# A change to a kernel

A Trainium2 kernel in Tile. Each change is traced through the code before it is run; then its result is given, and at the end why.

## The inputs

From the reference program:

~~~python
D_MODEL = 1024
BATCH = 1
SEQ = 256
DEPTH = 2
D_MIX = D_MODEL
POOL_WIDTH = D_MIX // 4
POOL_WINDOWS = (2, 4, 8, 16)
POOL_GROUP_DIM = POOL_WIDTH // len(POOL_WINDOWS)
NSA_WIDTH = D_MIX - POOL_WIDTH
N_Q_HEADS = 8
HEAD_DIM = NSA_WIDTH // N_Q_HEADS
N_KV_GROUPS = 2
HEADS_PER_GROUP = N_Q_HEADS // N_KV_GROUPS
KV_WIDTH = N_KV_GROUPS * HEAD_DIM
N_BRANCHES = 3
CMP_STRIDE = 16
CMP_BLOCK = 2 * CMP_STRIDE
SLC_BLOCK = 64
N_SELECT = 16
WINDOW = 512
Q_BLOCK = 128
D_FF = 2816
D_IN = POOL_WIDTH + NSA_WIDTH + 6 * KV_WIDTH + N_BRANCHES * N_Q_HEADS
ALPHA = (2.0 * DEPTH) ** 0.25
BETA = (8.0 * DEPTH) ** -0.25
LN_EPS = 1e-5
NEG_BIG = -1e30
SEL_BIG = 1e30
GRID_W = 64
CTX_LEN = 256
HEAD_DIM_2 = 64
A_Q_HEADS = 8
A_KV_HEADS = 2
B_HEADS = 4
B_KEY_DIM = 128
B_VAL_DIM = 128
HGRN_CHUNK = 32
C_HEADS = 16
NA_ROWS = 8
NA_COLS = 16
CONV_W = 3
ROPE_THETA = 10000.0
EPS = 1e-6
ATTN_SCALE = HEAD_DIM_2 ** -0.5
HGRN_SCALE = B_KEY_DIM ** -0.5
N_EVEN = (DEPTH + 1) // 2
def setup_inputs(seed=0):
    out = dict(first_inputs(seed))
    for name, value in second_inputs(seed + 1).items():
        if name != "x":
            out[name + "_2"] = value
    return out
def setup_inputs(seed=0):
    import zlib
    import numpy as np
    out = dict(_drawn_inputs(seed))
    spreads = {}
    factors = {'pool_scale': 8.0,
     'cmp_pos_k': 57.01,
     'cmp_pos_v': 8.0,
     'even_q_norm_2': 6.966,
     'even_k_norm_2': 8.0,
     'odd_rpb_2': 8.0,
     'ffn_conv_b_2': 4.206}
    for name, (base, spread) in spreads.items():
        noise = np.random.default_rng([zlib.crc32(name.encode()), seed]).standard_normal(out[name].shape)
        drawn = base * np.exp(spread * noise) if base else spread * noise
        out[name] = jnp.asarray(drawn.astype(out[name].dtype))
    for name, factor in factors.items():
        out[name] = (out[name] * factor).astype(out[name].dtype)
    return out
~~~

## The kernel

This version passes the check below. Parts that the changes do not touch are left out, as marked.

~~~python
import math
from contextlib import ExitStack
import numpy as np
import concourse.bass as bass
from concourse import mybir
F32 = mybir.dt.float32
F32R = mybir.dt.float32r
I32 = mybir.dt.int32
U8 = mybir.dt.uint8
AF = mybir.ActivationFunctionType
OP = mybir.AluOpType
AX = mybir.AxisListType
D = 1024
S = 256
FF = 2816
NF = FF // 128
JOBS = ((1, 2, 1, 1), (1, 2, 1, 4))
HSTEP = 2
UORDER = (0, 1, 2, 3, 4, 5, 10, 11, 12, 6, 7, 8, 9)
ALPHA = 4.0 ** 0.25
NEG = -1e30
RS_S = 13.340035430855922
RS_Q = ((-4.2429540123997, 5.2677255700648296), (-0.9036901085629149, 1.707548576012267))
class Kern:
    def __init__(self, tc, aps):
        self.tc, self.nc, self.a = tc, tc.nc, aps
        self.n = 0
        self.fence, self.nsplit = None, 0
    def uid(self, s):
        self.n += 1
        return f"{s}_{self.n}"
    def pool(self, name, bufs=1, psum=False, **kw):
        if psum:
            kw = dict(space=bass.MemoryType.PSUM)
        return self.tc.tile_pool(name=self.uid(name), bufs=bufs, reuse_waits="tile", **kw)
    def t(self, pool, shape, tag, dt=F32, bufs=None):
        kw = {} if bufs is None else dict(bufs=bufs)
        return pool.tile(list(shape), dt, tag=tag, name=self.uid(tag), **kw)
    def acc(self):
        return self.t(self.psum, [128, 512], "acc", bufs=4)
    def mm(self):
        return self.t(self.psum, [128, 512], "mm", bufs=self.nmm)
    def xb(self):
        return self.t(self.psum, [128, 512], "xb", bufs=4 - self.nmm)
    def act(self, out, in_, func=AF.Copy, **kw):
        return self.nc.scalar.activation(out, in_, func, **kw)
    def tt(self, out, a, b, op):
        return self.nc.vector.tensor_tensor(out, a, b, op=op)
    def ts(self, out, a, s1, s2, op0, op1=None):
        if op1 is None:
            self.nc.vector.tensor_scalar(out, a, s1, None, op0=op0)
        else:
            self.nc.vector.tensor_scalar(out, a, s1, s2, op0=op0, op1=op1)
    def stt(self, out, a, s, b, op0, op1, **kw):
        return self.nc.vector.scalar_tensor_tensor(out, a, s, b, op0=op0, op1=op1, **kw)
    def mmul(self, out, l, r, start, stop):
        self.nc.tensor.matmul(out, l, r, start=start, stop=stop)
    def tr(self, out, in_):
        p = in_.shape[0]
        self.nc.tensor.transpose(out, in_, self.ident[:p, :p])
    def rsqrt(self, x, n, scale, eps, pool=False):
        sm = self.small
        v, y, a, p, q = (self.t(sm, [128, n], f"rs{c}{n}") for c in "vyapq")
# ... lines 64 to 84 left out
        return y
    def split(self, src, n):
        raw = self.t(self.wp, [128, 1024], "wraw", bufs=4)
        self.nc.sync.dma_start(raw[:, :n], src)
        hi = self.t(self.wp, [128, 1024], "whi", F32R, bufs=self.wbufs)
        lo = self.t(self.wp, [128, 1024], "wlo", F32R, bufs=self.wbufs)
        with ExitStack() as es:
            if self.fence and self.nsplit > 0:
                for i in self.fence:
                    es.enter_context(self.after(i))
                if self.nsplit == 3:
                    self.fence = None
            self.nsplit += 1
            self.act(hi[:, :n], raw[:, :n])
            self.tt(lo[:, :n], raw[:, :n], hi[:, :n].bitcast(F32), OP.subtract)
        return hi, lo
    def after(self, i):
        return self.tc.issue_after(i.ins)
    def set_fence(self, ins):
        self.fence, self.nsplit = ins, 0
    def form_a(self, out, hi, lo, xh, xl, m, c0, c1):
        K = 8
        for k in range(K):
            wh, wl = hi[:, k * m:(k + 1) * m], lo[:, k * m:(k + 1) * m]
            self.mmul(out, wh, xh[:, k, c0:c1], k == 0, False)
            self.mmul(out, wh, xl[:, k, c0:c1], False, False)
            self.mmul(out, wl, xh[:, k, c0:c1], False, k == K - 1)
    def form_b(self, out, xh, xl, wh, wl, start, stop):
        self.mmul(out, xh, wh, start, False)
        self.mmul(out, xl, wh, False, False)
        self.mmul(out, xh, wl, False, stop)
    def hilo(self, hi, lo, src):
        return self.act(hi, src), self.tt(lo, src, hi.bitcast(F32), OP.subtract)
    def setup(self, cst):
# ... lines 119 to 123 left out
        def cut(*shape):
            nonlocal o
            n = int(np.prod(shape))
            v = c[:, o:o + n]
            o += n
            if len(shape) == 2:
                v = v.rearrange("p (a b) -> p a b", a=shape[0])
            return v
# ... lines 132 to 146 left out
    def setup_late(self):
        nc, a = self.nc, self.a
        self.late()
        nc.sync.dma_start(self.cols, a["cols"])
        with self.pool("hm") as hp:
            hm = self.t(hp, [128, 7, 128], "hm")
            nc.sync.dma_start(hm, a["hmask"])
            nc.vector.tensor_copy(self.hmask, hm)
    def col(self, name, i=0, n=1, p=128):
        o = self.coff[name] + i
        return self.cols[:p, o:o + n]
    def bcast_row(self, tile, name, off, n):
        src = self.a[name][off:off + n].partition_broadcast(128)
        self.nc.sync.dma_start(tile, src)
    def to_xt(self, src, xh, xl, t, scale=None, bias=None):
        for kk in range(2):
            ps = self.mm().rearrange("p (k t) -> p k t", k=4)
            for k in range(4):
                j = kk * 4 + k
                if isinstance(src, list):
                    w = src[0].shape[1]
                    self.tr(ps[:, k, :], src[j * 128 // w][:, j * 128 % w:j * 128 % w + 128])
                else:
                    self.tr(ps[:, k, :], src[:, j * 128:(j + 1) * 128])
            ts_ = slice(t * 128, (t + 1) * 128)
            if scale is None:
                last = self.hilo(xh[:, kk * 4:kk * 4 + 4, ts_], xl[:, kk * 4:kk * 4 + 4, ts_], ps)
            else:
                for k in range(0, 4, 2):
                    j = kk * 4 + k
                    xf = self.t(self.tmp, [128, 2, 128], "xf", bufs=4)
                    self.ts(xf[:, 0, :], ps[:, k, :], scale[:, j:j + 1], bias[:, j:j + 1], OP.mult, OP.add)
                    self.act(xf[:, 1, :], ps[:, k + 1, :], AF.Identity, scale=scale[:, j + 1:j + 2],
                             bias=bias[:, j + 1:j + 2])
                    last = self.hilo(xh[:, j:j + 2, ts_], xl[:, j:j + 2, ts_], xf)
        return last
    def ln(self, ys, c, xa, xh, xl, vec, alpha):
        nc = self.nc
        for t in range(2):
# ... lines 186 to 195 left out
            for i in range(4):
                x = xa[:, t, i * 256:(i + 1) * 256]
                if i % 2 == 0:
                    self.ts(x, x, mv[:, 0:1], rs, OP.subtract, OP.mult)
                else:
                    self.act(x, x, AF.Identity, scale=rs, bias=nb)
        if xh is not None:
            for t in range(2):
                last = self.to_xt(xa[:, t, :], xh, xl, t, self.col("ln_g", vec * 8, 8), self.col("ln_b", vec * 8, 8))
            self.set_fence(last)
            self.lnlast = last[1]
        for j in self.jobs:
            self.ctx_unit(j)
        def resid():
            gb, bb = (self.t(self.tmp, [128, 1024], "xn", bufs=2) for _ in range(2))
            self.bcast_row(gb, "ln_rows", vec * 2048, 1024)
            self.bcast_row(bb, "ln_rows", vec * 2048 + 1024, 1024)
            for t in range(2):
                self.stt(xa[:, t, :], xa[:, t, :], alpha, gb, OP.mult, OP.mult)
                self.stt(xa[:, t, :], bb, alpha, xa[:, t, :], OP.mult, OP.add)
        return resid
    def xt_tiles(self, pool, n):
        return (self.t(pool, [128, 8, n], "xh", F32R), self.t(pool, [128, 8, n], "xl", F32R))
    def down(self, src, nk, hfun, jobs=0):
        ys = [[self.acc() for _ in range(2)] for _ in range(2)]
        TAIL = self.wbufs - 1
        tail = []
        def go(k, w, h, t, ns=(0, 1)):
            for n in ns:
                sl = slice(n * 512, (n + 1) * 512)
                ts_ = slice(t * 128, (t + 1) * 128)
                self.form_b(ys[t][n], h[0][:, ts_], h[1][:, ts_], w[0][:, sl], w[1][:, sl], k == 0, k == nk - 1)
        for j in range(nk // 2):
            raw = src[j]
            for i in range(2):
                k = 2 * j + i
                w = self.split(raw[:, i * 1024:(i + 1) * 1024], 1024)
                h = hfun(k)
                if nk == NF and self.side is not None and k < nk - 4:
                    with self.after(h[2]):
                        next(self.side, None)
                if k < nk - TAIL:
                    go(k, w, h, 0)
                    go(k, w, h, 1)
                else:
                    tail.append((k, w, h))
        for t in range(2):
            for n in range(2):
                for k, w, h in tail:
                    go(k, w, h, t, (n,))
        self.jobs = [self.ctx_prep() for _ in range(jobs)]
        return ys
    def hsplit(self, h, n, bufs=5):
        hi = self.t(self.fp, [128, n], "hhi", F32R, bufs=bufs)
        lo = self.t(self.fp, [128, n], "hlo", F32R, bufs=bufs)
        return hi, lo, self.hilo(hi, lo, h)[1]
# ... lines 252 to 274 left out
        for which, src in ((0, kc), (1, vc)):
# ... lines 276 to 316 left out
    def hybrid(self, l, xh, xl, yh, yl, resid):
        nc, a = self.nc, self.a
        with self.pool("mix") as mp, ExitStack() as es:
# ... lines 320 to 330 left out
            gt = self.t(mp, [128, 2, 24], "gt")
            def proj(j, dst, scale=1.0, ps=None):
                raw = a["hyb_a"][l, j]
                ps = self.mm() if ps is None else ps()
                for i in range(2):
                    hi, lo = self.split(raw[:, i * 768:(i + 1) * 768], 768)
                    self.form_a(ps[:96, i * 256:(i + 1) * 256], hi, lo, xh, xl, 96, 0, 256)
                    if j > 1:
                        next(cmp, None)
                    if i == 0:
                        yield
                self.act(dst[:96], ps[:96].rearrange("p (a b) -> p a b", a=2), scale=scale)
                yield
            def run(*gs):
                for g in gs:
                    for _ in g:
                        pass
            def qproj(g, **kw):
                for j in range(2):
                    yield from proj(4 + g * 2 + j, qs[g][:, 2 * j:2 * j + 2, :], 96 ** -0.5, **kw)
# ... lines 351 to 384 left out
    def nsa(self, g, q, ks, kw, vt, kcmp, vblk, gv, yh, yl, mp, fill, jobs):
# ... lines 386 to 405 left out
        for t in range(2):
            L = 128 * (t + 1)
# ... lines 408 to 459 left out
        raw = self.a["hyb_u"][l]
        ps = self.mm()
# ... lines 462 to 482 left out
        for p0, tl, src in ((0, 0, s2[:, 0]), (64, 0, s4[:, 0]), (0, 1, s8), (64, 1, s16)):
            self.tt(w[p0:p0 + 64, tl, :], src[p0:p0 + 64, 16:], self.icnt[p0:p0 + 64, tl, :], OP.mult)
        self.tt(w, w, u[:, :, 16:], OP.subtract)
        ps = self.acc()
        yp = self.t(mp, [128, 2, 256], "yp")
# ... lines 488 to 498 left out
            def resid():
                self.setup_late()
                self.ts(xa, xa, ALPHA, None, OP.mult)
# ... lines 502 to 533 left out
        def load(l, n):
            if l < 2 and (l, n) not in raws:
                raws[l, n] = self.t(mp, [128, 1024], "mraw", bufs=2)
                nc.sync.dma_start(raws[l, n], a["w_mod"][l, n])
# ... lines 538 to 562 left out
    def mod_finish(self, cst):
        mc = self.modc
        for l in range(2):
            for s in range(2):
                nn = 16 if (l == 1 and s == 1) else 48
                o = 16 if (l == 0 and s == 1) else 0
                self.tt(mc[:, l, s, o:nn], mc[:, l, s, o:nn], self.col("b_mod", l * 48 + o, nn - o), OP.add)
        for l in range(2):
            for s in range(2):
                for j in range(2):
                    if (l, s, j) in ((1, 1, 1), (0, 1, 0)):
                        continue
                    self.stt(self.pre[:, l, s, j, :], mc[:, l, s, 8 + 24 * j:16 + 24 * j], 1.0,
                             self.col("norm_pre", (l * 2 + j) * 8, 8), OP.add, OP.mult)
        self.gw = self.t(cst, [128, 2, 2, 2, 8], "gwc")
        for l in range(2):
            for s in range(2 - l):
                for j in range(2):
                    self.tt(self.gw[:, l, s, j, :], mc[:, l, s, 16 + 24 * j:24 + 24 * j],
                            self.col("norm_post", (l * 2 + j) * 8, 8), OP.mult)
    def grow(self, pool, l, s, j):
        g = self.t(pool, [128, 1024], f"grow{s}")
        for kk in range(2):
            ps = self.mm()
            for k in range(4):
                c = self.gw[:, l, s, j, kk * 4 + k:kk * 4 + k + 1]
                self.nc.tensor.transpose(ps[:, k * 128:(k + 1) * 128], c.to_broadcast([128, 128]), self.ident)
            self.act(g[:, kk * 512:(kk + 1) * 512], ps)
        return g
    def pre_norm(self, x, xn, t, l, s, j, xh, xl):
        v = self.t(self.small, [128, 1], "pnv")
        self.act(xn, x, AF.Square, accum_out=v)
        r = self.rsqrt(v, 1, 1.0 / 1024, 1e-6)
        self.act(xn[:, :512], x[:, :512], scale=r)
        self.ts(xn[:, 512:], x[:, 512:], r, None, OP.mult)
        return self.to_xt(xn, xh, xl, t, self.pre[:, l, s, j, :], self.modc[:, l, s, 24 * j:24 * j + 8])
    def pre_norms(self, X, ts, l, j, xh, xl):
        for t in ts:
            xn = self.t(self.tmp, [128, 1024], "xn", bufs=2)
            self.set_fence(self.pre_norm(X[:, t, :], xn, t, l, 0 if t < 2 else 1, j, xh, xl))
    def post_half(self, n, y, g, tmp, v):
        sl = slice(n * 512, (n + 1) * 512)
        self.act(tmp[:, sl], y, AF.Square, accum_out=v[:, n:n + 1])
        self.tt(tmp[:, sl], y, g[:, sl], OP.mult)
    def post_norm(self, X, t, tmp, v):
        w = self.t(self.small, [128, 1], "qnw")
        self.tt(w, v[:, 0:1], v[:, 1:2], OP.add)
        r = self.rsqrt(w, 1, 1.0 / 1024, 1e-6)
        self.stt(X[:, t, :], tmp, r, X[:, t, :], OP.mult, OP.add)
    def post2(self, X, ys, g, yp):
        for t in range(2):
            tmp = self.t(self.tmp, [128, 1024], "xn", bufs=2)
            v = self.t(self.small, [128, 2], "qnv")
            for n in range(2):
                self.post_half(n, ys[t][n], g, tmp, v)
            self.post_norm(X, t, tmp, v)
    def down4(self, X, src, nk, hfun, gs, yp, ntail):
        yt = self.t(yp, [128, 4, 1024], "y4")
        v = self.t(yp, [128, 4, 2], "v4")
        def go(k, w, h, t, ys):
            ts_ = slice(t * 128, (t + 1) * 128)
            self.form_b(ys[t], h[0][:, ts_], h[1][:, ts_], w[0], w[1], k == 0, k == nk - 1)
        for n in range(2):
            ys = [self.acc() for _ in range(4)]
            tail = []
            k = 0
            while k < nk:
                c = min(4, nk - k)
                raw = src[n][:, k * 512:(k + c) * 512]
                for i in range(0, c, 2):
                    w = self.split(raw[:, i * 512:(i + 2) * 512], 1024)
                    for q in range(2):
                        kk = k + i + q
                        h = hfun(kk)
                        wq = [x[:, q * 512:(q + 1) * 512] for x in w]
                        if n == 1 and kk >= nk - ntail:
                            tail.append((kk, wq, h))
                        else:
                            for t in range(4):
                                go(kk, wq, h, t, ys)
                k += c
            for t in range(4):
                for kk, wq, h in tail:
                    go(kk, wq, h, t, ys)
                self.post_half(n, ys[t], gs[t // 2], yt[:, t, :], v[:, t, :])
                if n == 1:
                    self.post_norm(X, t, yt[:, t, :], v[:, t, :])
    def conv_up(self, l, nt, xh, xl, h, fp):
        ns = nt // 256
        a = self.a
        cw = lambda tap, i: self.col("conv_w", (l * 3 + tap) * 44 + i)
        for f in range(NF):
            raw = a["ffn_up"][l, f]
            us = []
            for j in range(2):
                hi, lo = self.split(raw[:, j * 1024:(j + 1) * 1024], 1024)
                ps = self.mm()
                self.form_a(ps[:, :nt], hi, lo, xh, xl, 128, 0, nt)
                i = j * 22 + f
                u = self.t(fp, [128, nt], f"cu{j}", bufs=2)
                self.act(u, ps[:, :nt], AF.Identity, scale=cw(1, i), bias=self.col("conv_b", l * 44 + i))
                uv = u.rearrange("p (s t) -> p s t", s=ns)
                pv = ps[:, :nt].rearrange("p (s t) -> p s t", s=ns)
                self.stt(uv[:, :, 1:], pv[:, :, :255], cw(0, i), uv[:, :, 1:], OP.mult, OP.add)
                self.stt(uv[:, :, :255], pv[:, :, 1:], cw(2, i), uv[:, :, :255], OP.mult, OP.add)
                us.append(u)
            th = self.t(fp, [128, nt], "cth", bufs=2)
            self.act(th, us[1], AF.Tanh, scale=0.5)
            self.stt(th, th, 1.0, us[1], OP.add, OP.mult)
            self.stt(h[:, f, :], th, 0.5, us[0], OP.mult, OP.mult)
    def unit_w(self, u):
        return [self.split(self.a["even_u"][u][:, i * 1024:(i + 1) * 1024], 1024) for i in range(2)]
    def unit(self, u, xh, xl, dst, ws=None):
        ws = self.unit_w(u) if ws is None else ws
        ps = self.xb()
        for i in range(2):
            hi, lo = ws[i]
            if u < 6:
                self.form_a(ps[:, i * 256:(i + 1) * 256], hi, lo, xh, xl, 128, 0, 256)
                continue
            for kk in range(4):
                k = i * 4 + kk
                w = slice(kk * 256, (kk + 1) * 256)
                for t in range(2):
                    ts_ = slice(t * 128, (t + 1) * 128)
                    self.form_b(ps[:, t * 256:(t + 1) * 256], xh[:, k, ts_], xl[:, k, ts_], hi[:, w], lo[:, w],
                                k == 0 and t == 0, k == 7 and t == 1)
        pv = ps.rearrange("p (a b) -> p a b", a=2)
        if u >= 6:
            self.act(dst, pv)
        elif u >= 2:
            self.act(dst, pv, AF.Tanh, scale=0.5)
            self.ts(dst, dst, 0.5, 0.5, OP.mult, OP.add)
        else:
            th = self.t(self.tmp, [128, 2, 256], "uth")
            self.act(th, pv, AF.Tanh, scale=0.5)
            self.stt(dst, th, 1.0, pv, OP.add, OP.mult)
    def unit_dst(self, u, q, F, pb, pa, T):
        tt, ts_ = slice(2 * T, 2 * T + 2), slice(T * 256, (T + 1) * 256)
        if u < 6:
            d, j = divmod(u, 2)
            hs = slice(2 * j, 2 * j + 2)
            return q[:, hs, ts_] if d == 0 else F[:, d - 1, T, hs, :]
        if u < 10:
            return pb[:, tt, (u - 6) * 256:(u - 5) * 256]
        return pa[:, tt, (u - 10) * 256:(u - 9) * 256]
    def ctx_prep(self):
        u = self.nunit
        self.nunit += 1
        return u, self.unit_w(u)
    def ctx_unit(self, job=None):
        u, ws = self.ctx_prep() if job is None else job
        d = self.t(self.cxp, [128, 2, 256], "ud")
        self.unit(u, *self.cx, d, ws)
        self.nc.sync.dma_start(self.spill[u], d)
    def even(self, X):
        nc, a = self.nc, self.a
        with self.pool("ep") as eb:
            pb = self.t(eb, [128, 4, 1024], "ptokb")
            pa = self.t(eb, [128, 4, 768], "ptoka")
            self.even_mix(X, pa, pb)
            with self.pool("po") as yp:
                xh, xl = self.xt_tiles(yp, 512)
                for t in (2, 3, 0, 1):
                    self.to_xt([pa[:, t, :512], pb[:, t, 512:]], xh, xl, t)
                gs = [self.grow(yp, 0, s, 0) for s in range(2)]
                self.down4(X, a["even_o"], 8, lambda k: (xh[:, k, :], xl[:, k, :]), gs, yp, 6)
    def even_mix(self, X, pa, pb):
        nc, a = self.nc, self.a
        with self.pool("ev") as ep, self.pool("hg") as hp, ExitStack() as es:
            q = self.t(ep, [128, 4, 512], "hq")
            F = self.t(ep, [128, 2, 2, 4, 256], "hf")
            with self.pool("xt") as xp:
                xh, xl = self.xt_tiles(xp, 256)
                self.pre_norms(X, range(2), 0, 0, xh, xl)
                while self.nunit < 13:
                    self.ctx_unit()
                for u in range(13):
                    nc.sync.dma_start(self.unit_dst(u, q, F, pb, pa, 1), self.spill[u])
                self.cxs.close()
                ap = es.enter_context(self.pool("ap", side="right"))
                hg = self.hgrn(X, q, F, pb, hp)
                at = self.attn_tiles(ap)
                pc = self.attn_prep(pa, (2, 3), *at, ap)
                pl = self.attn_prep(pa, (0, 1), *at, ap)
                for u in UORDER:
                    self.unit(u, xh, xl, self.unit_dst(u, q, F, pb, pa, 0))
                    for _ in range(HSTEP):
                        next(hg, None)
                    next(pc, None)
                    if u in UORDER[-4:]:
                        next(pl, None)
            for _ in pc:
                pass
            with self.pool("aa") as ap:
                hs = self.attn_heads(pa, pl, *at[1:], ap)
                for _ in hs:
                    next(hg, None)
                for _ in hg:
                    pass
        nc.sync.dma_start(X[:, 2:4, :], a["ctx"])
    def proj_b(self, src, w, nn, dst, xh, xl):
        for n in range(nn):
            ps = [self.acc() for _ in range(4)]
            for j in range(2):
                raw = src[n][:, j * 4 * w:(j + 1) * 4 * w]
                for i in range(2):
                    hi, lo = self.split(raw[:, i * 2 * w:(i + 1) * 2 * w], 2 * w)
                    for kk in range(2):
                        kx = j * 4 + i * 2 + kk
                        for t in range(4):
                            ts_ = slice(t * 128, (t + 1) * 128)
                            self.form_b(ps[t][:, :w], xh[:, kx, ts_], xl[:, kx, ts_], hi[:, kk * w:(kk + 1) * w],
                                        lo[:, kk * w:(kk + 1) * w], kx == 0, kx == 7)
            for t in range(4):
                self.act(dst[:, t, n * w:(n + 1) * w], ps[t][:, :w])
    def attn_tiles(self, ep):
        wr = self.t(ep, [128, 640], "qkw")
        self.bcast_row(wr, "qk_norm", 0, 640)
        return wr, self.t(ep, [128, 4, 512], "qT"), self.t(ep, [128, 512], "kT")
    def attn_prep(self, pt, ts, wr, qT, kT, ep):
        nc = self.nc
        e = nc.gpsimd
        kps = self.acc()
        for i, t in enumerate(ts):
            jk = self.t(ep, [128, 640], "rope")
# ... lines 789 to 818 left out
        nc.vector.tensor_copy(kT[:, ts[0] * 128:(ts[1] + 1) * 128], kps[:, :256])
    def attn_heads(self, pt, prep, qT, kT, ep):
        nc = self.nc
        for t in (2, 3, 0, 1):
# ... lines 823 to 839 left out
    def softmax_pv(self, ep, sp, nk, l, o, vfun):
        m = self.t(ep, [128, 1], "am", bufs=6)
        self.nc.vector.tensor_reduce(m, sp, axis=AX.X, op=OP.max, negate=True)
        P = self.t(ep, [128, 512], "aP", bufs=3)
        self.act(P[:, :nk * 128], sp, AF.Exp, bias=m, accum_out=l)
        self.pv(ep, P, nk, o, vfun)
    def pv(self, ep, P, nk, o, vfun):
        pp = self.acc()
        for kk in range(nk):
            self.tr(pp[:, kk * 128:(kk + 1) * 128], P[:, kk * 128:(kk + 1) * 128])
        pT = self.t(ep, [128, 512], "apT", bufs=3)
        self.act(pT[:, :nk * 128], pp[:, :nk * 128])
        for kk in range(nk):
            self.mmul(o, pT[:, kk * 128:(kk + 1) * 128], vfun(kk), kk == 0, kk == nk - 1)
    def hgrn(self, X, q, F, pb, ep):
# ... lines 855 to 860 left out
        kk = X[:, 2:4, :].rearrange("p d (h t) -> p d h t", h=4)
        PR = (slice(0, 2), slice(2, 4))
        def pick(v, off, *dims):
            return bass.AP(v.tensor, v.offset + off, [v.ap[0]] + [list(x) for x in dims])
        for st in (1, 0):
            T0 = st * 256
            sl = slice(T0, T0 + 256)
            A = self.t(ep, [128, 4, 2, 256], "hA")
# ... lines 869 to 871 left out
            def diag_view(ap, j, p):
                return ap[:, PR[p], j * 384:j * 384 + 128]
# ... lines 874 to 946 left out
            for j in range(2):
                t = st * 2 + j
                o = self.mm()
                for h in range(4):
                    oh = o[:, h * 128:(h + 1) * 128]
                    for sj in range(2):
                        self.mmul(oh, A[:, h, sj, j * 128:(j + 1) * 128],
                                  pb[:, st * 2 + sj, h * 128:(h + 1) * 128], sj == 0, st == 1 and sj == 1)
                    if st == 0:
                        for d in range(2):
# ... lines 957 to 961 left out
                r = self.rsqrt(v, 4, 1.0 / 128, 1e-6)
                bg = pb[:, t, 512:]
                y = self.t(ep, [128, 512], "hy")
                yv = y.rearrange("p (h d) -> p h d", h=4)
                self.tt(yv, o.rearrange("p (h d) -> p h d", h=4), r[:, :, None].to_broadcast([128, 4, 128]), OP.mult)
                self.stt(yv, yv, 0.5, ow[:, None, :].to_broadcast([128, 4, 128]), OP.mult, OP.mult)
                jk = self.t(ep, [128, 512], "hkT", bufs=2)
                self.act(jk, bg, AF.Tanh, scale=0.5)
                self.stt(jk, jk, 1.0, bg, OP.add, OP.mult)
                self.tt(bg, y, jk, OP.mult)
                yield
    def odd(self, X, ytok):
        nc, a = self.nc, self.a
        with self.pool("od") as ep:
            xh, xl = self.xt_tiles(ep, 512)
            self.pre_norms(X, range(4), 1, 0, xh, xl)
            vt = self.t(ep, [128, 4, 1024], "ovt")
            self.proj_b(a["odd_v"], 512, 2, vt, xh, xl)
            for hg in range(2):
                os = lss = None
                for j in range(hg * 4, hg * 4 + 4):
                    kT = self.t(ep, [128, 512], "okT", bufs=3)
                    qT = self.t(ep, [128, 256], "oqT", bufs=3)
                    raw = a["odd_a"][j]
                    for i in range(2):
                        hi, lo = self.split(raw[:, i * 1024:(i + 1) * 1024], 1024)
                        ps = self.xb()
                        n = 512 if i == 0 else 256
                        self.form_a(ps[:, :n], hi, lo, xh, xl, 128, 0, n)
                        if i == 0:
                            self.act(kT, ps)
                        else:
                            self.act(qT, ps[:, :256], scale=0.125)
                    if os is None:
                        os = [self.acc(), self.acc()]
                        lss = [self.t(ep, [128, 8], "ols", bufs=4) for _ in range(2)]
                    bt = self.t(ep, [128, 2, 2, 256], "rpb", bufs=2)
                    nc.sync.dma_start(bt.rearrange("p a b c -> p (a b c)"), a["rpb"][j])
                    for hh in range(2):
                        h = 2 * j + hh
                        p0 = hh * 64
                        hq = h % 8
                        for t in range(2):
                            sp = self.mm()
                            self.mmul(sp, qT[p0:p0 + 64, t * 128:(t + 1) * 128], kT[p0:p0 + 64, :], True, True)
                            P = self.t(ep, [128, 512], "oP", bufs=4)
                            m = self.t(ep, [128, 2], "om", bufs=6)
                            nc.vector.tensor_tensor_reduce(P[:, :256], sp[:, :256], bt[:, hh, t, :], -1.0, -NEG,
                                                           op0=OP.add, op1=OP.min, accum_out=m[:, 0:1])
                            nc.vector.tensor_reduce(m[:, 1:2], sp[:, 256:], axis=AX.X, op=OP.max, negate=True)
                            self.tt(m[:, 0:1], m[:, 0:1], m[:, 1:2], OP.min)
                            l2 = self.t(ep, [128, 2], "ol2", bufs=6)
                            self.act(P[:, :256], P[:, :256], AF.Exp, scale=-1.0, bias=m[:, 0:1], accum_out=l2[:, 0:1])
                            self.act(P[:, 256:], sp[:, 256:], AF.Exp, bias=m[:, 0:1], accum_out=l2[:, 1:2])
                            self.tt(lss[t][:, hq:hq + 1], l2[:, 0:1], l2[:, 1:2], OP.add)
                            self.pv(ep, P, 4, os[t][:, hq * 64:(hq + 1) * 64],
                                    lambda kk: vt[:, kk, h * 64:(h + 1) * 64])
                for t in range(2):
                    nc.vector.reciprocal(lss[t], lss[t])
                    self.tt(ytok[:, t, hg * 512:(hg + 1) * 512].rearrange("p (h d) -> p h d", d=64),
                            os[t].rearrange("p (h d) -> p h d", d=64),
                            lss[t][:, :, None].to_broadcast([128, 8, 64]), OP.mult)
    def ffn2(self, X, l, nt):
        a = self.a
        with self.pool("fh") as fp:
            self.fp = fp
            h = self.t(fp, [128, NF, nt], "h")
            with self.pool("fx") as xp:
                xh, xl = self.xt_tiles(xp, nt)
                self.pre_norms(X, range(nt // 128), l, 1, xh, xl)
                self.conv_up(l, nt, xh, xl, h, xp)
            with self.pool("fo") as yp:
                self.fp = yp
                gs = [self.grow(yp, l, s, 1) for s in range(nt // 256)]
                if nt == 512:
                    self.down4(X, a["ffn_d0"], NF, lambda k: self.hsplit(h[:, k, :], nt, 8), gs, yp, 6)
                else:
                    ys = self.down(a["ffn_d1"], NF, lambda k: self.hsplit(h[:, k, :], nt, 5))
                    self.post2(X, ys, gs[0], yp)
    def odd_layer(self, X):
        nc, a = self.nc, self.a
        with self.pool("oy") as yp:
            ytok = self.t(yp, [128, 2, 1024], "ytok")
            self.odd(X, ytok)
            with self.pool("ox") as xp:
                xh, xl = self.xt_tiles(xp, 256)
                for t in range(2):
                    self.to_xt(ytok[:, t, :], xh, xl, t)
                g = self.grow(xp, 1, 0, 0)
                ys = self.down(a["odd_o"], 8, lambda k: (xh[:, k, :], xl[:, k, :]))
                self.post2(X, ys, g, xp)
    def build(self):
        nc, a = self.nc, self.a
        with self.pool("cst") as cst, self.pool("small", bufs=4) as small, self.pool("tmp") as tmp:
            self.small, self.tmp = small, tmp
            X = self.t(cst, [128, 4, 1024], "X")
# ... lines 1058 to 1060 left out
            with self.pool("w") as wp:
                self.wp, self.wbufs, self.nunit = wp, 4, 0
                with self.pool("ps1", psum=True) as psum:
                    self.psum, self.nmm = psum, 2
                    with ExitStack() as self.cxs:
                        self.cxp = self.cxs.enter_context(self.pool("cx", side="right"))
                        sp = self.cxs.enter_context(self.tc.tile_pool(name="sp", bufs=1, space=bass.MemoryType.DRAM))
                        self.spill = sp.tile([13, 128, 2, 256], F32, tag="spill", name="spill")
                        with self.pool("mod") as mp:
                            self.side = self.mod_steps(X, cst, mp)
                            self.block1(X)
                            for _ in self.side:
                                pass
                            self.side = None
                            self.mod_finish(cst)
                        self.even(X)
                with self.pool("ps3", psum=True) as psum:
                    self.psum, self.nmm = psum, 4
                    self.ffn2(X, 0, 512)
                with self.pool("ps4", psum=True) as psum:
                    self.psum, self.nmm = psum, 2
                    self.odd_layer(X)
                with self.pool("ps5", psum=True) as psum:
                    self.psum, self.nmm = psum, 4
                    self.ffn2(X, 1, 256)
                for t in range(2):
                    nc.sync.dma_start(a["out"][:, t, :], X[:, t, :])
COLS = [("ln_g", 48), ("ln_b", 48), ("pool_scale", 4), ("cmp_pos", 128), ("b_mod", 96),
        ("norm_pre", 32), ("norm_post", 32), ("conv_w", 264), ("conv_b", 88)]
def _consts():
    f = np.float32
# ... lines 1092 to 1113 left out
def _lay(i):
    c = np.ascontiguousarray
    def fa(w, m):
        k, n = w.shape
        return w.reshape(k // 128, 128, n // m, m).transpose(2, 1, 0, 3)
    def colv(v):
        v = v.reshape(-1, v.shape[-1] // 128, 128)
        return v.transpose(2, 0, 1).reshape(128, -1)
    def kout(w):
        return w.reshape(-1, 2, 128, 1024).transpose(0, 2, 1, 3).reshape(-1, 128, 2048)
    def pair(g, u):
        return np.stack([fa(g, 128), fa(u, 128)], axis=2).reshape(-1, 128, 2048)
    L = range(2)
# ... lines 1127 to 1160 left out
    parts = [colv(ln[:, 0]), colv(ln[:, 1]), colv(i["pool_scale"]), pos.reshape(128, -1), colv(i["b_mod_2"]),
             colv(npre), colv(npost), colv(i["ffn_conv_w_2"]), colv(i["ffn_conv_b_2"])]
# ... lines 1163 to 1175 left out
    o["qk_norm"] = c(np.concatenate([np.tile(i["even_q_norm_2"][0], 8), np.tile(i["even_k_norm_2"][0], 2)]))
    o["out_norm"] = c(i["hgrn_out_norm_2"][0])
    wq = i["odd_w_qkv_2"][0]
# ... lines 1179 to 1195 left out
def kernel(**inputs):
    import concourse.bacc as _bacc
    import concourse.tile as _tile
    from concourse.bass_utils import run_bass_kernel_spmd as _run
    arrays = _lay({k: np.asarray(v) for k, v in inputs.items()})
    nc = _bacc.Bacc("TRN2", target_bir_lowering=False, num_devices=1)
    aps = {k: nc.dram_tensor(k, v.shape, mybir.dt.from_np(v.dtype), kind="ExternalInput").ap() for k, v in arrays.items()}
    aps["out"] = nc.dram_tensor("out", (128, 2, 1024), F32, kind="ExternalOutput").ap()
    with _tile.TileContext(nc) as tc:
        Kern(tc, aps).build()
    r = _run(nc, [arrays], core_ids=[0])
    return np.ascontiguousarray(r.results[0]["out"].transpose(1, 0, 2)).reshape(1, S, D)
~~~

## The check

Each version is built for the chip and then run in the instruction-level simulator with its race detector on. The run must end, and the outputs must be finite and agree with the reference within bounds. A version can fail by a data race, a semaphore race, a deadlock, NaN or inf, wrong values, a read of memory that it has not written, or a refusal by the build. The simulator fills memory that was never written with NaN and refuses most reads of bytes that still belong to an earlier tile. Tile gives a tile its slot at its first write; tiles of one tag take their slots in the order in which the code first writes them, while other ready work may be reordered; a deadlock over slots is found when the kernel is built. The race detector takes semaphore waits and drains, with what follows from them, as order. Queue order serves between TensorE's matmuls and transposes, except in the row-tile case below; on another engine it does not order a compute instruction's write after an earlier compute instruction's read, whatever the distance. It also counts as data races, when nothing orders them, two engines on one PSUM bank and 32-partition quadrant, reads included; two matmuls from different row tiles of one tiling mode into one bank and quadrant; and two Pool instructions in which different Q7 cores both read or both write the same 16 partitions, the cores being counted from each operand's start partition. A wait on an engine's compute instruction covers its earlier compute instructions. Most reads of SBUF or PSUM bytes last written under another tensor's name are refused, padding included.

## Change 1, to the kernel above

~~~diff
--- before.py
+++ after.py
@@ -14,7 +14,7 @@
 S = 256
 FF = 2816
 NF = FF // 128
-JOBS = ((1, 2, 1, 1), (1, 2, 1, 4))
+JOBS = ((1, 1, 1, 1), (1, 1, 1, 6))
 HSTEP = 2
 UORDER = (0, 1, 2, 3, 4, 5, 10, 11, 12, 6, 7, 8, 9)
 ALPHA = 4.0 ** 0.25
@@ -158,9 +158,9 @@
     def bcast_row(self, tile, name, off, n):
         src = self.a[name][off:off + n].partition_broadcast(128)
         self.nc.sync.dma_start(tile, src)
-    def to_xt(self, src, xh, xl, t, scale=None, bias=None):
+    def to_xt(self, src, xh, xl, t, scale=None, bias=None, psum=None):
         for kk in range(2):
-            ps = self.mm().rearrange("p (k t) -> p k t", k=4)
+            ps = (psum or self.mm)().rearrange("p (k t) -> p k t", k=4)
             for k in range(4):
                 j = kk * 4 + k
                 if isinstance(src, list):
@@ -214,8 +214,8 @@
                 self.stt(xa[:, t, :], xa[:, t, :], alpha, gb, OP.mult, OP.mult)
                 self.stt(xa[:, t, :], bb, alpha, xa[:, t, :], OP.mult, OP.add)
         return resid
-    def xt_tiles(self, pool, n):
-        return (self.t(pool, [128, 8, n], "xh", F32R), self.t(pool, [128, 8, n], "xl", F32R))
+    def xt_tiles(self, pool, n, bufs=None):
+        return tuple(self.t(pool, [128, 8, n], c, F32R, bufs) for c in ("xh", "xl"))
     def down(self, src, nk, hfun, jobs=0):
         ys = [[self.acc() for _ in range(2)] for _ in range(2)]
         TAIL = self.wbufs - 1
@@ -599,7 +599,7 @@
     def pre_norms(self, X, ts, l, j, xh, xl):
         for t in ts:
             xn = self.t(self.tmp, [128, 1024], "xn", bufs=2)
-            self.set_fence(self.pre_norm(X[:, t, :], xn, t, l, 0 if t < 2 else 1, j, xh, xl))
+            self.set_fence(self.pre_norm(X[:, t, :], xn, t % 2, l, t // 2, j, xh, xl))
     def post_half(self, n, y, g, tmp, v):
         sl = slice(n * 512, (n + 1) * 512)
         self.act(tmp[:, sl], y, AF.Square, accum_out=v[:, n:n + 1])
@@ -616,60 +616,61 @@
             for n in range(2):
                 self.post_half(n, ys[t][n], g, tmp, v)
             self.post_norm(X, t, tmp, v)
-    def down4(self, X, src, nk, hfun, gs, yp, ntail):
+    def down4(self, X, src, nk, prep, pick, gs, yp, ntail, banks, done):
         yt = self.t(yp, [128, 4, 1024], "y4")
         v = self.t(yp, [128, 4, 2], "v4")
+        order = (2, 3, 0, 1)
         def go(k, w, h, t, ys):
-            ts_ = slice(t * 128, (t + 1) * 128)
-            self.form_b(ys[t], h[0][:, ts_], h[1][:, ts_], w[0], w[1], k == 0, k == nk - 1)
+            self.form_b(ys[t], *pick(h, t), w[0], w[1], k == 0, k == nk - 1)
         for n in range(2):
-            ys = [self.acc() for _ in range(4)]
+            ys = {t: banks(n, t)() for t in order}
             tail = []
-            k = 0
-            while k < nk:
-                c = min(4, nk - k)
-                raw = src[n][:, k * 512:(k + c) * 512]
-                for i in range(0, c, 2):
-                    w = self.split(raw[:, i * 512:(i + 2) * 512], 1024)
-                    for q in range(2):
-                        kk = k + i + q
-                        h = hfun(kk)
-                        wq = [x[:, q * 512:(q + 1) * 512] for x in w]
-                        if n == 1 and kk >= nk - ntail:
-                            tail.append((kk, wq, h))
-                        else:
-                            for t in range(4):
-                                go(kk, wq, h, t, ys)
-                k += c
-            for t in range(4):
+            for k in range(0, nk, 2):
+                w = self.split(src[n][:, k * 512:(k + 2) * 512], 1024)
+                for q in range(2):
+                    h = prep(k + q)
+                    wq = [x[:, q * 512:(q + 1) * 512] for x in w]
+                    if k >= nk - ntail[n]:
+                        tail.append((k + q, wq, h))
+                    else:
+                        for t in order:
+                            go(k + q, wq, h, t, ys)
+            for t in order:
                 for kk, wq, h in tail:
                     go(kk, wq, h, t, ys)
                 self.post_half(n, ys[t], gs[t // 2], yt[:, t, :], v[:, t, :])
                 if n == 1:
                     self.post_norm(X, t, yt[:, t, :], v[:, t, :])
-    def conv_up(self, l, nt, xh, xl, h, fp):
+                    done(t)
+    def conv_up(self, l, nt, parts, h, fp):
+        a = self.a
+        for f0, nf in [(0, 2)] + [(f, 1) for f in range(2, NF)]:
+            ws = [self.split(a["ffn_up"][l, f0 + i // 2][:, i % 2 * 1024:(i % 2 + 1) * 1024], 1024)
+                  for i in range(2 * nf)]
+            ps = [self.mm() for _ in ws]
+            for xh, xl, c in parts:
+                for w, p in zip(ws, ps):
+                    self.form_a(p[:, c:c + 256], *w, xh, xl, 128, 0, 256)
+            for i in range(nf):
+                self.conv(l, f0 + i, nt, ps[2 * i:2 * i + 2], h, fp)
+    def conv(self, l, f, nt, pss, h, fp):
         ns = nt // 256
-        a = self.a
         cw = lambda tap, i: self.col("conv_w", (l * 3 + tap) * 44 + i)
-        for f in range(NF):
-            raw = a["ffn_up"][l, f]
-            us = []
-            for j in range(2):
-                hi, lo = self.split(raw[:, j * 1024:(j + 1) * 1024], 1024)
-                ps = self.mm()
-                self.form_a(ps[:, :nt], hi, lo, xh, xl, 128, 0, nt)
-                i = j * 22 + f
-                u = self.t(fp, [128, nt], f"cu{j}", bufs=2)
-                self.act(u, ps[:, :nt], AF.Identity, scale=cw(1, i), bias=self.col("conv_b", l * 44 + i))
-                uv = u.rearrange("p (s t) -> p s t", s=ns)
-                pv = ps[:, :nt].rearrange("p (s t) -> p s t", s=ns)
-                self.stt(uv[:, :, 1:], pv[:, :, :255], cw(0, i), uv[:, :, 1:], OP.mult, OP.add)
-                self.stt(uv[:, :, :255], pv[:, :, 1:], cw(2, i), uv[:, :, :255], OP.mult, OP.add)
-                us.append(u)
-            th = self.t(fp, [128, nt], "cth", bufs=2)
-            self.act(th, us[1], AF.Tanh, scale=0.5)
-            self.stt(th, th, 1.0, us[1], OP.add, OP.mult)
-            self.stt(h[:, f, :], th, 0.5, us[0], OP.mult, OP.mult)
+        us = []
+        for j in range(2):
+            i = j * 22 + f
+            ps = pss[j]
+            u = self.t(fp, [128, nt], f"cu{j}", bufs=2)
+            self.act(u, ps[:, :nt], AF.Identity, scale=cw(1, i), bias=self.col("conv_b", l * 44 + i))
+            uv = u.rearrange("p (s t) -> p s t", s=ns)
+            pv = ps[:, :nt].rearrange("p (s t) -> p s t", s=ns)
+            self.stt(uv[:, :, 1:], pv[:, :, :255], cw(0, i), uv[:, :, 1:], OP.mult, OP.add)
+            self.stt(uv[:, :, :255], pv[:, :, 1:], cw(2, i), uv[:, :, :255], OP.mult, OP.add)
+            us.append(u)
+        th = self.t(fp, [128, nt], "cth", bufs=2)
+        self.act(th, us[1], AF.Tanh, scale=0.5)
+        self.stt(th, th, 1.0, us[1], OP.add, OP.mult)
+        self.stt(h[:, f, :], th, 0.5, us[0], OP.mult, OP.mult)
     def unit_w(self, u):
         return [self.split(self.a["even_u"][u][:, i * 1024:(i + 1) * 1024], 1024) for i in range(2)]
     def unit(self, u, xh, xl, dst, ws=None):
@@ -715,18 +716,26 @@
         d = self.t(self.cxp, [128, 2, 256], "ud")
         self.unit(u, *self.cx, d, ws)
         self.nc.sync.dma_start(self.spill[u], d)
+    def ctx_ahead(self, X, l, j):
+        self.ctxp = ExitStack()
+        x = self.xt_tiles(self.ctxp.enter_context(self.pool("xc", side="right")), 256)
+        return x, lambda t: t >= 2 and self.pre_norms(X, (t,), l, j, *x)
     def even(self, X):
         nc, a = self.nc, self.a
         with self.pool("ep") as eb:
             pb = self.t(eb, [128, 4, 1024], "ptokb")
             pa = self.t(eb, [128, 4, 768], "ptoka")
             self.even_mix(X, pa, pb)
+            xc, done = self.ctx_ahead(X, 0, 1)
             with self.pool("po") as yp:
-                xh, xl = self.xt_tiles(yp, 512)
+                xs = [self.xt_tiles(yp, 256, 2) for _ in range(2)]
+                gs = [self.grow(yp, 0, s, 0) for s in range(2)]
                 for t in (2, 3, 0, 1):
-                    self.to_xt([pa[:, t, :512], pb[:, t, 512:]], xh, xl, t)
-                gs = [self.grow(yp, 0, s, 0) for s in range(2)]
-                self.down4(X, a["even_o"], 8, lambda k: (xh[:, k, :], xl[:, k, :]), gs, yp, 6)
+                    self.to_xt([pa[:, t, :512], pb[:, t, 512:]], *xs[t // 2], t % 2, psum=self.mm if t > 1 else self.xb)
+                self.down4(X, a["even_o"], 8, lambda k: k,
+                           lambda k, t: [x[:, k, t % 2 * 128:(t % 2 + 1) * 128] for x in xs[t // 2]],
+                           gs, yp, (8, 8), lambda n, t: self.mm if t > 1 else self.acc, done)
+        return xc
     def even_mix(self, X, pa, pb):
         nc, a = self.nc, self.a
         with self.pool("ev") as ep, self.pool("hg") as hp, ExitStack() as es:
@@ -761,21 +770,17 @@
                 for _ in hg:
                     pass
         nc.sync.dma_start(X[:, 2:4, :], a["ctx"])
-    def proj_b(self, src, w, nn, dst, xh, xl):
-        for n in range(nn):
-            ps = [self.acc() for _ in range(4)]
-            for j in range(2):
-                raw = src[n][:, j * 4 * w:(j + 1) * 4 * w]
-                for i in range(2):
-                    hi, lo = self.split(raw[:, i * 2 * w:(i + 1) * 2 * w], 2 * w)
-                    for kk in range(2):
-                        kx = j * 4 + i * 2 + kk
-                        for t in range(4):
-                            ts_ = slice(t * 128, (t + 1) * 128)
-                            self.form_b(ps[t][:, :w], xh[:, kx, ts_], xl[:, kx, ts_], hi[:, kk * w:(kk + 1) * w],
-                                        lo[:, kk * w:(kk + 1) * w], kx == 0, kx == 7)
-            for t in range(4):
-                self.act(dst[:, t, n * w:(n + 1) * w], ps[t][:, :w])
+    def odd_v(self, vt, x, xc):
+        for n in range(2):
+            ws = [self.split(self.a["odd_v"][n][:, i * 1024:(i + 1) * 1024], 1024) for i in range(4)]
+            for t0, xp in ((2, xc), (0, x)):
+                ps = [self.acc(), self.acc()]
+                for k in range(8):
+                    w = [y[:, k % 2 * 512:(k % 2 + 1) * 512] for y in ws[k // 2]]
+                    for t in range(2):
+                        self.form_b(ps[t], *(y[:, k, t * 128:(t + 1) * 128] for y in xp), *w, k == 0, k == 7)
+                for t in range(2):
+                    self.act(vt[:, t0 + t, n * 512:(n + 1) * 512], ps[t])
     def attn_tiles(self, ep):
         wr = self.t(ep, [128, 640], "qkw")
         self.bcast_row(wr, "qk_norm", 0, 640)
@@ -970,13 +975,13 @@
                 self.stt(jk, jk, 1.0, bg, OP.add, OP.mult)
                 self.tt(bg, y, jk, OP.mult)
                 yield
-    def odd(self, X, ytok):
+    def odd(self, X, ytok, xc):
         nc, a = self.nc, self.a
         with self.pool("od") as ep:
-            xh, xl = self.xt_tiles(ep, 512)
-            self.pre_norms(X, range(4), 1, 0, xh, xl)
+            x = self.xt_tiles(ep, 256)
+            self.pre_norms(X, range(2), 1, 0, *x)
             vt = self.t(ep, [128, 4, 1024], "ovt")
-            self.proj_b(a["odd_v"], 512, 2, vt, xh, xl)
+            self.odd_v(vt, x, xc)
             for hg in range(2):
                 os = lss = None
                 for j in range(hg * 4, hg * 4 + 4):
@@ -986,8 +991,9 @@
                     for i in range(2):
                         hi, lo = self.split(raw[:, i * 1024:(i + 1) * 1024], 1024)
                         ps = self.xb()
-                        n = 512 if i == 0 else 256
-                        self.form_a(ps[:, :n], hi, lo, xh, xl, 128, 0, n)
+                        if i == 0:
+                            self.form_a(ps[:, 256:], hi, lo, *xc, 128, 0, 256)
+                        self.form_a(ps[:, :256], hi, lo, *x, 128, 0, 256)
                         if i == 0:
                             self.act(kT, ps)
                         else:
@@ -1021,28 +1027,35 @@
                     self.tt(ytok[:, t, hg * 512:(hg + 1) * 512].rearrange("p (h d) -> p h d", d=64),
                             os[t].rearrange("p (h d) -> p h d", d=64),
                             lss[t][:, :, None].to_broadcast([128, 8, 64]), OP.mult)
-    def ffn2(self, X, l, nt):
+    def ffn2(self, X, l, xc=None):
         a = self.a
+        nt = 256 if xc is None else 512
         with self.pool("fh") as fp:
             self.fp = fp
             h = self.t(fp, [128, NF, nt], "h")
             with self.pool("fx") as xp:
-                xh, xl = self.xt_tiles(xp, nt)
-                self.pre_norms(X, range(nt // 128), l, 1, xh, xl)
-                self.conv_up(l, nt, xh, xl, h, xp)
+                x = self.xt_tiles(xp, 256)
+                self.pre_norms(X, range(2), l, 1, *x)
+                self.conv_up(l, nt, [(*x, 0)] if xc is None else [(*xc, 256), (*x, 0)], h, xp)
             with self.pool("fo") as yp:
                 self.fp = yp
                 gs = [self.grow(yp, l, s, 1) for s in range(nt // 256)]
-                if nt == 512:
-                    self.down4(X, a["ffn_d0"], NF, lambda k: self.hsplit(h[:, k, :], nt, 8), gs, yp, 6)
+                if xc is not None:
+                    self.ctxp.close()
+                    xc, done = self.ctx_ahead(X, 1, 0)
+                    self.down4(X, a["ffn_d0"], NF, lambda k: self.hsplit(h[:, k, :], nt, 8),
+                               lambda h, t: [x[:, t * 128:(t + 1) * 128] for x in h[:2]],
+                               gs, yp, (0, 6), lambda n, t: self.mm if n else self.acc, done)
                 else:
                     ys = self.down(a["ffn_d1"], NF, lambda k: self.hsplit(h[:, k, :], nt, 5))
                     self.post2(X, ys, gs[0], yp)
-    def odd_layer(self, X):
+        return xc
+    def odd_layer(self, X, xc):
         nc, a = self.nc, self.a
         with self.pool("oy") as yp:
             ytok = self.t(yp, [128, 2, 1024], "ytok")
-            self.odd(X, ytok)
+            self.odd(X, ytok, xc)
+            self.ctxp.close()
             with self.pool("ox") as xp:
                 xh, xl = self.xt_tiles(xp, 256)
                 for t in range(2):
@@ -1073,16 +1086,16 @@
                                 pass
                             self.side = None
                             self.mod_finish(cst)
-                        self.even(X)
+                        xc = self.even(X)
                 with self.pool("ps3", psum=True) as psum:
                     self.psum, self.nmm = psum, 4
-                    self.ffn2(X, 0, 512)
+                    xc = self.ffn2(X, 0, xc)
                 with self.pool("ps4", psum=True) as psum:
                     self.psum, self.nmm = psum, 2
-                    self.odd_layer(X)
+                    self.odd_layer(X, xc)
                 with self.pool("ps5", psum=True) as psum:
                     self.psum, self.nmm = psum, 4
-                    self.ffn2(X, 1, 256)
+                    self.ffn2(X, 1)
                 for t in range(2):
                     nc.sync.dma_start(a["out"][:, t, :], X[:, t, :])
 COLS = [("ln_g", 48), ("ln_b", 48), ("pool_scale", 4), ("cmp_pos", 128), ("b_mod", 96),
~~~

### Trace

1. The hunks in order.
- `JOBS` changes how many context units run at each point.
- `to_xt` can take another PSUM allocator.
- `xt_tiles` takes `bufs`.
- `pre_norms` writes column block `t % 2` with `s = t // 2`.
- `down4` gets `prep`, `pick`, a tail per half, `banks`, `done` and the order 2, 3, 0, 1.
- `conv_up` takes parts and handles f = 0, 1 together; `conv` is split off.
- `ctx_ahead` opens a right-side pool `xc`.
- `even` uses two xh/xl pairs.
- `odd_v` replaces `proj_b`.
- `odd`, `ffn2`, `odd_layer` and `build` hand `xc` on.

2. Do the `JOBS` counts still cover the 13 units? The old rows sum to 5 + 8 = 13 and the new ones to 4 + 9 = 13. The consumers in `hybrid`, `nsa` and `block1` are partly left out. With weights per position, the old use is 2a+4b+2c+5d and must not exceed 13 entries of `spill`. All weights 1 give exactly 13, and the new sum 2+2+2+7 is 13 as well. Any shortfall is filled by `while self.nunit < 13`. The counts hold.

3. Can six prepared jobs deadlock on four `whi` slots? If the 6 reaches `down`, `self.jobs = [self.ctx_prep() ...]` makes 12 splits. Split 5 needs a slot that unit 0's matmuls free. These come later in the code, but they read only splits 1 and 2, `self.cx` and an `xb` bank, and none of those needs split 5. The slot order of `whi` stays code order, and the scheduler may bring the matmuls forward. The splits are traced before `set_fence` in `ln`, so the new fence cannot hold them. No cycle is visible, although the fence lines in the hidden parts cannot be checked.

4. `pre_norms`: t = 0, 1 give s = 0 and blocks 0, 1. t = 2, 3 give s = 1 and blocks 0, 1 of a 256-wide tile. Are the constants for s = 1 written? `mod_finish` skips (1,1,1) and (0,1,0). `ctx_ahead(X, 0, 1)` uses (0,1,1) and `ctx_ahead(X, 1, 0)` uses (1,1,0), and both are written. The shift of (1,1,0) is `modc` columns 0:8, within `nn = 16`.

5. `even`, PSUM in ps1: acc 4, mm 2, xb 2, eight banks. `to_xt` takes mm for t = 2, 3 and xb for t = 0, 1. In `down4`, nk = 8 and ntail = 8, so `k >= 0` sends everything to the tail. Four splits per half fill four `whi` slots exactly. Each `whi` tile of n = 1 waits until the t = 1 matmuls of n = 0 have read the one whose slot it takes, and those matmuls need no later split.

6. Does `done` deadlock on the two mm banks with n = 1? All four `ys` are created early, but slots come at first writes. The mm order is ys[2], A and B of `to_xt` for t = 2, ys[3], then C and D. A takes the second bank. B takes the bank freed by `post_half` of ys[2] or by the `ts` and `act` reads of A. Nothing held depends on a later tile.

7. `down4` in ps3, nk = 22. n = 0 has ntail 0, so no k reaches 22 and all go direct into acc. n = 1 sends k = 0..15 direct into four mm banks, first written as 2, 3, 0, 1. Tail k = 16..21 holds three splits of four and six hsplits of eight. A waits for ys[2]. B may want ys[3]'s bank, whose tail matmuls have their operands and can be scheduled first. Last trip t = 1: `done(1)` is false and does nothing. The `k == 0` start and `k == nk - 1` stop are met once per bank.

8. Are the operands right? In `even`, `pick` gives `x[:, k, t % 2 * 128 ...]` of `xs[t // 2]`, filled by `to_xt(..., *xs[t // 2], t % 2, ...)`. Tags xh and xl have `bufs` 2, so both pairs live together. In `ffn2` the slices of h run over 512 tokens by t. `h[:2]` drops the instruction. All match.

9. `conv_up`: the pair (0, 2) makes four splits and four mm banks, with `nmm` = 4 in ps3 and ps5. i = 0..3 reads f0 + 0, 0, 1, 1 with halves 0, 1, 0, 1. `ps[2*i:2*i+2]` pairs them. f = 2..21 use two each. In ps3 each bank gets the context group in columns 256:512 and then the other in 0:256. Does the second start damage the first? The Trainium skill, "PSUM — Partial Sum Buffer", says that first_mm clears bits over the bank, not data. The first group has ended by then, since `for xh, xl, c in parts` finishes it before the next part and matmuls into one tile keep queue order. The sums survive.

10. The fence in `conv_up`: split 0 is free and splits 1 to 3 follow the last hilo of `pre_norms`. That hilo needs no split. In `odd_v` the same four splits apply. No circle.

11. `odd_v`: 4 splits per n, each 1024 columns, two k per split; `ws[k // 2]` and `k % 2` match the former indexing. acc pairs use the four banks in turn. vt rows 2, 3 come from `xc` and 0, 1 from `x`. In `odd`, kT columns 256: come from `xc` and :256 from `x`, groups one after another in an xb bank; `xb` has 2 banks in ps4. qT uses `x` only, 256 columns.

12. Who writes `xc` before its first read? `done(2)` and `done(3)` write blocks 0 and 1 for all eight k, after `post_norm` of the same t. X rows 2 and 3 are loaded at the end of `even_mix` and finished by that `post_norm`. The later `ffn2` replaces `xc` after `conv_up` has read the old one, and `odd_layer` closes the pool after `odd`. Right-side pools: cx is closed in `even_mix` and ap ends there too, so `xc` is opened and closed alone on its side, as a stack allows.

13. Space, in bytes, at `fo` in the first `ffn2`.
- h 45056, grows 8192, y4 16384, hhi and hlo 32768, `xc` 16384: 118784.
- The w pool 49152, X 16384, tmp (xn, xf, uth) 14336: total 198656.
- The Trainium skill's "SBUF — State Buffer" gives about 208 KiB usable, 212992. That leaves 14336 for the constants and small.
- Known constants: cols 3136, ident 512, icnt 2048, modc 768, pre and gw 512, hmask from 896 up: about 8 KB. Small is perhaps 2 to 3 KB.

The rest of cst lies in left-out lines of `setup`, so the total cannot be formed. It is close, with a few KiB unaccounted. In `po` of `even` the sum is 28672 + 32768 + 8192 + 16384 + 16384 = 102400, lower than this.

14. Engine legality: `(psum or self.mm)()` returns a PSUM tile that ACT and DVE read. No Pool access was added. ACT and DVE both read ys[t] in `post_half` and the bank in `conv`; these are accesses within one tile, which are serialised by bank. The F32R operands `xh` and `xl` of `form_a` come from `hilo` as before.

15. Weighing: no order, slot or index fault is found. The riskiest new access is the read of `xc` in `conv_up` and `odd`, written ahead inside `down4`; `t >= 2 and self.pre_norms(X, (t,), l, j, *x)` after `post_norm` closes it. The remaining doubts are the SBUF total in step 13 and the hidden users of `JOBS`. The forecast is a pass, with a refusal for space as the next likeliest result.

Verdict before the run: it passes the check (chance of passing: 77 in 100).

### Result

The version passed the check.

## Why change 1 passed

A near version deadlocked:

~~~text
DeadlockException: Deadlock detected!
Tile whi_2680_15177 (needed by I-15179, InstActivation from kernel.py::46) is waiting for a slot of tag 'whi' of pool 'w_8' (bufs=4); all of that tag's slots are held by whi_2664_15045, whi_2667_15051, whi_2670_15057, whi_2673_15063.
Tile wraw_2773_15566 (needed by I-15567, InstDMACopy from kernel.py::88) is waiting for a slot of tag 'wraw' of pool 'w_8' (bufs=4); all of that tag's slots are held by wraw_2679_15175, wraw_2682_15181, wraw_2685_15187, wraw_2688_15193.
Tile xh_2639_14951 (needed by I-15014, InstActivation from kernel.py::46) is waiting for a slot of tag 'xh' of pool 'po_2638' (bufs=1); all of that tag's slots are held by xh_2641_14953.
[cut]
~~~

From that version to this one:

~~~diff
--- before.py
+++ after.py
@@ -215,6 +215,6 @@
                 self.stt(xa[:, t, :], bb, alpha, xa[:, t, :], OP.mult, OP.add)
         return resid
-    def xt_tiles(self, pool, n):
-        return (self.t(pool, [128, 8, n], "xh", F32R), self.t(pool, [128, 8, n], "xl", F32R))
+    def xt_tiles(self, pool, n, bufs=None):
+        return tuple(self.t(pool, [128, 8, n], c, F32R, bufs) for c in ("xh", "xl"))
     def down(self, src, nk, hfun, jobs=0):
         ys = [[self.acc() for _ in range(2)] for _ in range(2)]
@@ -729,5 +729,5 @@
             xc, done = self.ctx_ahead(X, 0, 1)
             with self.pool("po") as yp:
-                xs = [self.xt_tiles(yp, 256) for _ in range(2)]
+                xs = [self.xt_tiles(yp, 256, 2) for _ in range(2)]
                 gs = [self.grow(yp, 0, s, 0) for s in range(2)]
                 for t in (2, 3, 0, 1):
~~~

In `even` both pairs of `xs` share the tags `xh` and `xl` of pool `po`, whose default is `bufs=1`, and both must live at once. `down4` reads `xs[1]` (t = 2, 3) and then `xs[0]` (t = 0, 1) in n = 0, and `xs[1]` again in n = 1. `self.xt_tiles(yp, 256, 2)` gives each pair its own slot.

The near version had one. `xh_2641` was first written by `to_xt` for t = 2. `xh_2639` waits for its slot, since t = 0, 1 come later. With `(8, 8)` every k is tail, so the four splits of n = 0 (`whi_2664`, `whi_2667`, `whi_2670`, `whi_2673`) stay held until the t = 0, 1 matmuls have read them. These need `xh_2639`. `xh_2641` is released only after the n = 1 matmuls of t = 2, 3, which need `whi_2680`, and that waits for one of the four. The circle is closed; the `wraw` wait follows from it.

Mapping the ids to the n = 0 and n = 1 splits is likely, read from the order of creation. The deciding rule comes from the code and the message: a tag's slot is freed only after its tile's last access, read or write. `xl` has the same count and is changed with it.

On a chip. No chip run of this version is shown, and a pass in the simulator leaves that open.

The trace in hindsight. The forecast was right. Step 8 decided it: "Tags xh and xl have `bufs` 2, so both pairs live together", with step 5 showing that all four splits are held through the tail. It did not run the circle with one slot.

Step 13 is false in "cols 3136": the lengths in `COLS` add up to 740 columns, 2960 bytes. Its other sums recount correctly.

Step 2 rested on hidden users of `JOBS`, step 3 partly on hidden fence lines, and step 13 on a guess for small. The pass settles that everything fits the space, that the job counts work and that the fences close no circle.

To carry over. When a helper that makes fixed-tag tiles is called twice in one pool and both results are read later, check that the tag has a slot for each, and follow the last reader of each tile through the weight slots held meanwhile.
